# A change to a kernel

A Trainium2 kernel in Tile. Each change is traced through the code before it is run; then its result is given, and at the end why.

## The inputs

From the reference program:

~~~python
D_MODEL = 2048
BATCH = 1
SEQ = 512
DEPTH = 1
RW_HEADS = 16
RW_HEAD = 64
RW_DIM = RW_HEADS * RW_HEAD
DECAY_LORA = 96
ICLR_LORA = 96
GATE_LORA = 256
GN_EPS = 64e-5
ATT_HEADS = 16
ATT_KV_HEADS = 4
ATT_GROUP = ATT_HEADS // ATT_KV_HEADS
ATT_HEAD = 64
ATT_Q_DIM = ATT_HEADS * ATT_HEAD
ATT_KV_DIM = ATT_KV_HEADS * ATT_HEAD
WINDOW = 128
BLOCK = 128
D_FF = 5632
CONV_W = 3
RMS_EPS = 1e-6
NEG_BIG = -1e30
RW_SHIFT_COLS = 3 * RW_DIM + DECAY_LORA + ICLR_LORA + GATE_LORA
ATT_COLS = ATT_Q_DIM + 2 * ATT_KV_DIM
GATE_COLS = 2 * D_MODEL
IN_COLS = RW_SHIFT_COLS + ATT_COLS + GATE_COLS
kernel_name = "hybrid_rwkv7_swa_gated_convffn"
_drawn_inputs = setup_inputs
def setup_inputs(seed: int = 0) -> dict:
    key = jax.random.key(seed)
    ks = jax.random.split(key, 26)
    f32 = jnp.float32
    L = DEPTH
    nrm = lambda k, shape, s: jax.random.normal(k, shape, f32) * s
    return {
        "x": nrm(ks[0], (BATCH, SEQ, D_MODEL), 1.0),
        "norm1_g": 1.0 + nrm(ks[1], (L, D_MODEL), 0.02),
        "w_in": nrm(ks[2], (L, D_MODEL, IN_COLS), D_MODEL ** -0.5),
        "rw_mu": jax.random.uniform(ks[3], (L, RW_SHIFT_COLS), f32),
        "rw_w0": jax.random.uniform(ks[4], (L, RW_DIM), f32, -6.0, -1.0),
        "rw_w2": nrm(ks[5], (L, DECAY_LORA, RW_DIM), 0.1 * DECAY_LORA ** -0.5),
        "rw_a0": nrm(ks[6], (L, RW_DIM), 0.5),
        "rw_a2": nrm(ks[7], (L, ICLR_LORA, RW_DIM), ICLR_LORA ** -0.5),
        "rw_g2": nrm(ks[8], (L, GATE_LORA, RW_DIM), GATE_LORA ** -0.5),
        "rw_k_k": 0.85 + nrm(ks[9], (L, RW_DIM), 0.02),
        "rw_k_a": 1.0 + nrm(ks[10], (L, RW_DIM), 0.02),
        "rw_r_k": nrm(ks[11], (L, RW_HEADS, RW_HEAD), 0.1),
        "rw_gn_w": 1.0 + nrm(ks[12], (L, RW_DIM), 0.02),
        "rw_gn_b": nrm(ks[13], (L, RW_DIM), 0.02),
        "q_norm_g": 1.0 + nrm(ks[14], (L, ATT_HEAD), 0.02),
        "k_norm_g": 1.0 + nrm(ks[15], (L, ATT_HEAD), 0.02),
        "attn_sinks": nrm(ks[16], (L, ATT_HEADS), 0.5),
        "w_branch": nrm(ks[17], (L, RW_DIM + ATT_Q_DIM, D_MODEL), RW_DIM ** -0.5),
        "w_out": nrm(ks[18], (L, D_MODEL, D_MODEL), D_MODEL ** -0.5),
        "norm2_g": 1.0 + nrm(ks[19], (L, D_MODEL), 0.02),
        "w_up": nrm(ks[20], (L, D_MODEL, 2 * D_FF), D_MODEL ** -0.5),
        "conv_w": nrm(ks[21], (L, CONV_W, 2 * D_FF), CONV_W ** -0.5),
        "conv_b": nrm(ks[22], (L, 2 * D_FF), 0.02),
        "w_down": nrm(ks[23], (L, D_FF, D_MODEL), D_FF ** -0.5),
    }
def setup_inputs(seed=0):
    import zlib
    import numpy as np
    out = dict(_drawn_inputs(seed))
    spreads = {}
    factors = {'norm1_g': 4.031,
     'rw_w2': 64.0,
     'rw_k_k': 200.0,
     'rw_k_a': 8.0,
     'rw_gn_w': 200.0,
     'rw_gn_b': 200.0,
     'q_norm_g': 200.0,
     'k_norm_g': 200.0,
     'attn_sinks': 31.4,
     'norm2_g': 32.272,
     'conv_b': 32.296}
    for name, (base, spread) in spreads.items():
        noise = np.random.default_rng([zlib.crc32(name.encode()), seed]).standard_normal(out[name].shape)
        drawn = base * np.exp(spread * noise) if base else spread * noise
        out[name] = __import__('jax').numpy.asarray(drawn.astype(out[name].dtype))
    for name, factor in factors.items():
        out[name] = (out[name] * factor).astype(out[name].dtype)
    return out
~~~

## The kernel

This version passes the check below. Parts that the changes do not touch are left out, as marked.

~~~python
from contextlib import ExitStack
import concourse.bass as bass
import concourse.tile as tile
import numpy as np
from concourse import mybir
from concourse._compat import with_exitstack
F32 = mybir.dt.float32
F32R = mybir.dt.float32r
F16 = mybir.dt.float16
I32 = mybir.dt.int32
AF = mybir.ActivationFunctionType
ALU = mybir.AluOpType
AX = mybir.AxisListType
PSUM = bass.MemoryType.PSUM
DRAM = bass.MemoryType.DRAM
P = 128
S = 512
NT = S // P
HD = 64
C = 64
NCH = S // C
BLK = 128
WIN = 128
RMS_EPS = 1e-6
GN_EPS = 64e-5
SQE = float(np.exp(-0.5))
LEVELS = (1, 2, 4, 8, 16, 32)
SG = 4096.0
GATES_PER_PAIR = 3
# ... lines 30 to 54 left out
    def z_tiles(self):
        c = []
        for t in range(self.NKV):
            c += [self.c_ka + t * P, self.c_va + t * P]
        c += [self.c_q + t * P for t in range(self.NQ)]
        c += [self.c_wd, self.c_ad] + [self.c_gd + t * P for t in range(self.GL // P)]
        for p in range(self.NP):
            c += [getattr(self, "c_" + n) + p * P for n in "krv"]
        return c + [self.c_zr + t * P for t in range(2 * self.NK)]
CONST_PARTS = (
# ... lines 65 to 68 left out
CONST_AT = {}
# ... lines 70 to 73 left out
NCONST = _at
def shape_constants():
    out = np.zeros((P, NCONST), np.float32)
    def put(nm, a):
        o, n = CONST_AT[nm]
        out[:, o : o + n] = a
# ... lines 80 to 92 left out
    same = si // C == ti // C
# ... lines 94 to 101 left out
PROWS = {}
def param_rows(d):
    rows, at = {}, 0
    for nm, n in (
        ("mu", 3 * d.NP), ("a0", d.NP), ("k_k", d.NP), ("k_a", d.NP), ("r_k", d.NP), ("gn_w", d.NP),
        ("gn_b", d.NP), ("n1g", d.NK), ("n2g", d.NK), ("mugd", d.GL // P), ("muwd", 1), ("muad", 1),
        ("qg", 1), ("kg", 1),
    ):
        rows[nm] = at
        at += n
    assert at <= P
    return rows
@with_exitstack
def block_kernel(ctx: ExitStack, tc: tile.TileContext, d: Dims, a: dict, out: bass.AP):
    nc = tc.nc
    act, dve, pool, pe, sync = nc.scalar, nc.vector, nc.gpsimd, nc.tensor, nc.sync
    NK, NP, NQ, NKV, NF = d.NK, d.NP, d.NQ, d.NKV, d.NF
    const = ctx.enter_context(tc.tile_pool(name="const", bufs=1))
    dram = ctx.enter_context(tc.tile_pool(name="scratch", bufs=1, space=DRAM))
    o_rw_d = [dram.tile([P, S], F32, name=f"o_rw_d{p}") for p in range(NP)]
    o_at_d = dram.tile([d.QD, S], F32, name="o_at_d")
    gate_d = dram.tile([2 * d.D, S], F32, name="gate_d")
    x1_d = dram.tile([S, d.D], F32, name="x1_d")
    DH = d.D // 2
    NB = {"o": NK // 4, "dn": NF // 4}
    right_d = {w: [dram.tile([7, P, 2, S // 2], F32, name=f"h_{w}{j}") for j in range(n)] for w, n in NB.items()}
    sum_d = {w: {m: [dram.tile([2, P, DH], F32, name=f"{m}_{w}{j}") for j in range(n)] for m in ("s1", "s2", "s3", "s4")}
             for w, n in NB.items()}
    NPRE = 4
    up_d = {(f, n): dram.tile([P, DH], F32, name=f"{n}_u{f}") for f in range(NPRE) for n in ("s3", "s1", "P6", "P3")}
    ident = const.tile([P, P], F32, name="ident")
    sync.dma_start(ident, a["cst"][:, :P])
    ncv = 2 * NF
    par = const.tile([P, P + 4 * ncv], F32, name="par")
    abc = ExitStack()
    cstp = abc.enter_context(tc.tile_pool(name="cstp", bufs=1))
    cst = cstp.tile([P, NCONST - P], F32, name="cst")
    omu = cstp.tile([P, P], F32, name="omu")
    xd = a["x"]
    GF = 4
    BIG = max(NK * S, 4 * GF * S)
    big1 = abc.enter_context(tc.tile_pool(name="big1", bufs=1))
    wp = {"n": 0, "step": 3}
    for nm in ("raw", "hl"):
        wp[nm] = abc.enter_context(tc.tile_pool(name="w" + nm, bufs=4, reuse_waits="tile"))
    xin = ExitStack()
    p0 = xin.enter_context(tc.tile_pool(name="x0", bufs=1))
    xt = [p0.tile([P, d.D], F32, name=f"xi{t}") for t in range(NT)]
    for t in range(NT):
        sync.dma_start(xt[t], xd[t * P : (t + 1) * P])
    K = {nm: cst[:, o - P : o - P + n] for nm, (o, n) in CONST_AT.items() if o}
    PR = param_rows(d)
    pcol = par[:, :P]
    cw = par[:, P:].rearrange("p (j n) -> p j n", j=4)
    sinkb = cstp.tile([P, d.HQ], F32, name="sinkb")
    half = cstp.tile([P, 3, NP], F32, name="half")
    qgs = cstp.tile([P, 1], F32, name="qgs")
    def col(nm, i=0):
        return pcol[:, PR[nm] + i : PR[nm] + i + 1]
    def rsqrt_small(pl, ss, scale, eps, mx=None, tag="rq"):
        n = ss.shape[-1]
        tl = [pl.tile([P, 8], F32, name=f"{tag}{i}", tag=f"{tag}{i}", bufs=2)[:, :n] for i in range(3)]
        v, y, t = tl
        if mx is not None:
            dve.tensor_scalar(v, ss, mx, None, op0=ALU.max)
        else:
            dve.tensor_scalar(v, ss, scale, eps, op0=ALU.mult, op1=ALU.add)
        dve.tensor_scalar(t.bitcast(I32), v.bitcast(I32), 1, None, op0=ALU.logical_shift_right)
        dve.tensor_scalar(y.bitcast(I32), t.bitcast(I32), -1, 0x5F3759DF, op0=ALU.mult, op1=ALU.add)
        dve.tensor_scalar(v, v, -0.5, None, op0=ALU.mult)
        for _ in range(3):
            dve.tensor_tensor(t, y, y, op=ALU.mult)
            dve.tensor_tensor(t, t, v, op=ALU.mult)
            dve.scalar_tensor_tensor(y, t, 1.5, y, op0=ALU.add, op1=ALU.mult)
        return y
    pin = tc.keep_in_program_order
    def free(ins):
        return ins
    def split(hi, lo, src, pin=free):
        pin(act.activation(hi, src, AF.Copy))
        pin(dve.tensor_tensor(lo, src, hi.bitcast(F32) if hi.dtype == F32R else hi, op=ALU.subtract))
    def quarter(w, src, c):
        return sum_d[w][src][c] if isinstance(src, str) else a["w_" + w][src[0], src[1], 2 * c : 2 * c + 2]
    jobs, up_jobs = [], []
    for f in range(NPRE):
        w, t = a["w_up"][f], {n: up_d[f, n] for n in ("s3", "s1", "P6", "P3")}
        up_jobs += [(t["s3"], w[0, 0], w[1, 0]), (t["s1"], w[1, 0], w[1, 1]), (t["P6"], w[0, 0], t["s1"]),
                    (t["P3"], t["P6"], w[0, 1])]
    for w in ("o", "dn"):
        for kinds in (
# ... lines 192 to 194 left out
        ):
            jobs += [(sum_d[w][n][c][q], *(quarter(w, x, c)[q] for x in (first, second)))
                     for c in range(NB[w]) for q in range(2) for n, first, second in kinds]
    def sums_along():
        if not jobs:
            return lambda: None
        dst, first, second = jobs.pop(0)
        pin(sync.dma_start(dst, first, max_dma_last_dim=4096))
        return lambda: pool.dma_start(dst, second, accum_op=ALU.add, max_dma_last_dim=4096)
    def up_sum():
        if up_jobs:
            dst, *parts = up_jobs.pop(0)
            for i, src in enumerate(parts):
                pin(pool.dma_start(dst, src, accum_op=ALU.add if i else ALU.bypass, max_dma_last_dim=4096))
    def load_w(src):
        nk, ncol = src.shape[1:]
        n = nk * ncol
        raw = wp["raw"].tile([P, 512], F32, name="raw", tag="raw")[:, :n].rearrange("p (k c) -> p k c", c=ncol)
        wp["last"] = sync.dma_start(raw, src)
        hi = wp["hl"].tile([P, 512], F32R, name="whi", tag="whi")[:, :n].rearrange("p (k c) -> p k c", c=ncol)
        lo = wp["hl"].tile([P, 512], F32R, name="wlo", tag="wlo")[:, :n].rearrange("p (k c) -> p k c", c=ncol)
        act.activation(hi, raw, AF.Copy)
        dve.tensor_tensor(lo, raw, hi.bitcast(F32), op=ALU.subtract)
        wp["n"] += 1
        if wp["n"] % wp["step"] == 0:
            sums_along()()
        return hi, lo
    def project(acc, src, xhi, xlo, pre=()):
        nk = src.shape[1]
        for k0 in range(0, nk, 4):
            n = min(4, nk - k0)
            whi, wlo = pre[k0 // 4] if k0 // 4 < len(pre) else load_w(src[:, k0 : k0 + n])
            for j in range(n):
                k = k0 + j
                first, last = k == 0, k == nk - 1
                pe.matmul(acc, whi[:, j], xhi[:, k], start=first, stop=False)
                pe.matmul(acc, whi[:, j], xlo[:, k], start=False, stop=False)
                pe.matmul(acc, wlo[:, j], xhi[:, k], start=False, stop=last)
# ... lines 233 to 240 left out
    id16 = cstp.tile([P, P], F16, name="id16")
    def big(pl, nm, tag, dt=F32R):
        return pl.tile([P, BIG], dt, name=nm, tag=tag)
    def by_k(t, n=NK):
        return t[:, : n * S].rearrange("p (k s) -> p k s", s=S)
    pa = ExitStack()
    if True:
# ... lines 248 to 250 left out
        with tc.tile_pool(name="x0_ps", bufs=6, space=PSUM) as ps0:
            ssum = p0.tile([P, NT], F32, name="ssum")
            HT = NT // 2
            for h in range(2):
                for t in range(h * HT, (h + 1) * HT):
                    sq = p0.tile([P, d.D], F32, name="sqx", tag="sqx", bufs=1)
# ... lines 257 to 261 left out
            for h in range(2):
                hs = slice(h * HT * P, (h + 1) * HT * P)
                for k in range(NK):
                    ps = ps0.tile([P, HT * P], F32, name="ps_x", tag="x")
# ... lines 266 to 272 left out
        accp = pa.enter_context(tc.tile_pool(name="accA", bufs=3, space=PSUM, side="right", reuse_waits="tile"))
        def ztile(c0):
            acc = accp.tile([P, S], F32, name="acc", tag="acc")
            project(acc, zt[c0], xhi, xlo, first.pop(c0, ()))
            return acc
        gp = pa.enter_context(tc.tile_pool(name="gate", bufs=1, side="right"))
        gates = list(range(2 * NK))
        def emit_gate():
            if not gates:
                return
            i = gates.pop(0)
            acc = ztile(d.c_zr + i * P)
            g = gp.tile([P, S], F32, name="gt", tag="gt")
            act.activation(g, acc, AF.Tanh, scale=0.5)
            act.dma_start(gate_d[i * P : (i + 1) * P], g)
        def head_stats(ps, sq):
            dst = ps[:, 0 : 2 * NT].rearrange("p (h t) -> p t h", h=2)
            for t in range(NT):
                pe.matmul(dst[:, t], sq[:, t * P : (t + 1) * P], K["sel2"], start=True, stop=True)
        def head_rows(pl, ps, rs, tag="lg", bufs=1):
            pe.transpose(ps[0 : 2 * NT, 0:P], rs, ident)
            sm = pl.tile([2 * NT, P], F32, name="rsT", tag="rsT", bufs=2)
            dve.tensor_copy(sm, ps[0 : 2 * NT, 0:P])
            rd = dram.tile([2 * NT, P], F32, name="rsd", tag="rsd", bufs=4)
            sync.dma_start(rd, sm)
            rb = pl.tile([P, S], F32, name="rsb", tag=tag, bufs=bufs)
            src = rd.rearrange("(h t) c -> h (t c)", h=2)
            for h in range(2):
                sync.dma_start(rb[h * HD : (h + 1) * HD], src[h : h + 1].to_broadcast([HD, S]))
            return rb
        with ExitStack() as pt:
            ap_ = pt.enter_context(tc.tile_pool(name="att", bufs=1, reuse_waits="tile"))
            sps = pt.enter_context(tc.tile_pool(name="sc_ps", bufs=1, space=PSUM, reuse_waits="tile"))
            mps = pt.enter_context(tc.tile_pool(name="mi_ps", bufs=3, space=PSUM, reuse_waits="tile"))
            def small():
                return mps.tile([P, S], F32, name="mi", tag="mi")
            unscaled = []
            def finish():
                if unscaled:
                    dst, z, rb, then = unscaled.pop()
                    pin(dve.tensor_tensor(dst, z, rb, op=ALU.mult))
                    then()
            def qk_norm(acc, gain, dst, then=lambda: None):
                z = ap_.tile([P, S], F32, name="zq", tag="zq", bufs=3)
                dve.tensor_scalar(z, acc, gain, None, op0=ALU.mult)
                sq = ap_.tile([P, S], F32, name="sqq", tag="sqq", bufs=2)
                act.activation(sq, acc, AF.Square)
                ps = small()
                head_stats(ps, sq)
                rs = rsqrt_small(ap_, ps[:, 0 : 2 * NT], 1.0 / HD, RMS_EPS)
                rb = head_rows(ap_, small(), rs, bufs=2)
                finish()
                unscaled.append((dst, z, rb, then))
            NHK = d.KVD // HD
            kd = [ap_.tile([P, S], F32, name=f"kd{h}") for h in range(NHK)]
            vhl = ap_.tile([P, NT, NHK, 2, HD], F32R, name="vhl")
            for t in range(NKV):
                acc = ztile(d.c_ka + t * P)
                kn = ap_.tile([P, S], F32, name="kn", tag="kn", bufs=2)
                def copies(t=t, kn=kn):
                    for h in range(2):
                        for e in range(2):
                            act.dma_start(kd[2 * t + h][e * HD : (e + 1) * HD], kn[h * HD : (h + 1) * HD])
                qk_norm(acc, col("kg"), kn, copies)
                acc = ztile(d.c_va + t * P)
                vf = ap_.tile([P, S], F32, name="vf", tag="zq", bufs=3)
# ... lines 339 to 344 left out
            GQ = d.HQ // NHK
            def queries(g):
                qn = []
                for j in range(GQ // 2):
                    acc = ztile(d.c_q + (g * GQ // 2 + j) * P)
                    q = ap_.tile([P, S], F32, name=f"qn{j}", tag=f"qn{j}", bufs=2)
                    qk_norm(acc, qgs, q)
                    qn.append(q)
                return qn
            nxt = queries(0)
            for g in range(NHK):
# ... lines 356 to 361 left out
                oT = ap_.tile([P, GQ // 2, S], F32, name="oT", tag="oT", bufs=2)
                for n in range(NT):
# ... lines 364 to 366 left out
                    scp = [sps.tile([P, GQ // 2, 2 * BLK], F32, name=f"scp{e}", tag=f"scp{e}") for e in range(2)]
# ... lines 368 to 372 left out
                    sc = ap_.tile([P, GQ, 2 * BLK], F32, name="sc", tag="sc", bufs=2)
                    pr_ = ap_.tile([P, GQ, 2 * BLK], F32, name="pr", tag="pr", bufs=2)
# ... lines 375 to 378 left out
                    st = ap_.tile([P, 4, GQ], F32, name="st", tag="st", bufs=2)
# ... lines 380 to 392 left out
                    phl = [ap_.tile([P, 2, GQ, BLK], F32R, name=f"p{e}", tag=f"p{e}", bufs=2) for e in ("hi", "lo")]
# ... lines 394 to 405 left out
                    ol = ap_.tile([HD, S], F32, name="ol", tag="ol", bufs=2)
# ... lines 407 to 412 left out
        with ExitStack() as pr:
            lp = pr.enter_context(tc.tile_pool(name="lora", bufs=1, reuse_waits="tile"))
            zp_ = pr.enter_context(tc.tile_pool(name="zpad", bufs=1, reuse_waits="tile"))
            bd = pr.enter_context(tc.tile_pool(name="bd", bufs=1, reuse_waits="tile"))
            wk = pr.enter_context(tc.tile_pool(name="wk", bufs=1, reuse_waits="tile"))
            blk = pr.enter_context(tc.tile_pool(name="blk_ps", bufs=3, space=PSUM, reuse_waits="tile"))
            chn = pr.enter_context(tc.tile_pool(name="chn_ps", bufs=1, space=PSUM, reuse_waits="tile"))
            zpads = []
            for i in range(2):
                z = zp_.tile([P, S + 1], F32, name=f"zpad{i}")
                pool.memset(z[:, 0:1], 0.0)
                zpads.append(z)
            def shifted(acc, mucol, dst, i):
                z = zpads[i]
                act.activation(z[:, 1:], acc, AF.Identity, scale=pcol[:, mucol : mucol + 1])
                dve.scalar_tensor_tensor(dst, acc, omu[:, mucol : mucol + 1], z[:, 0:S], op0=ALU.mult, op1=ALU.add)
            def wtile(tag, bufs=1):
                return wk.tile([P, S], F32, name=tag, tag=tag, bufs=bufs)
            def bulk():
                return blk.tile([P, S], F32, name="bulk", tag="bulk")
            NG = d.GL // P
            thw = lp.tile([P, S], F32, name="thw")
            ads = lp.tile([P, 1 + NG, S], F32, name="ads")
# ... lines 436 to 442 left out
            adz = ads[:, 0]
            shifted(acc, PR["muad"], adz, 1)
            if d.AL < P:
                dve.memset(adz[d.AL : P], 0.0)
            for i in range(NG):
                acc = ztile(d.c_gd + i * P)
                t = wtile("lw")
                shifted(acc, PR["mugd"] + i, t, i % 2)
                act.activation(t, t, AF.Tanh, scale=0.5)
                dve.tensor_scalar(ads[:, 1 + i], t, 0.5, 0.5, op0=ALU.mult, op1=ALU.add)
            HV = ((0, C), (C, P))
            BAR = bd.tile([P, NCH, 2, 2, C], F32, name="BAR")
            BX, BKK = (bd.tile([P, NCH, P], F32, name=n) for n in ("BX", "BKK"))
            W2 = bd.tile([P, NCH, 4, C], F32, name="W2")
            AI = bd.tile([P, 2, NCH, P], F16, name="AI")
            BT = bd.tile([P, 2, NCH, P], F16, name="BT")
            AB, SV, UV = (bd.tile([P, NCH, 2, C], F32, name=n) for n in ("AB", "SV", "UV"))
            GY = bd.tile([P, NCH, 2, C], F32, name="GY")
            for h, (lo, hi) in enumerate(HV):
                ol, oh = HV[1 - h]
                pool.memset(BAR[ol:oh, :, h], 0.0)
                pool.memset(BX[lo:hi, :, ol:oh], 0.0)
                pool.memset(SV[lo:hi, 0, h], 0.0)
            Et = bd.tile([P, NCH, C + 1], F32, name="Et")
            pool.memset(Et[:, :, 0:1], 1.0)
            def r3(ap, c=C):
                return ap.rearrange("p (n c) -> p n c", c=c)
            def lora(ps, w, lo, hi):
                for i in range(lo, hi):
                    pe.matmul(ps, w[:, i], ads[:, i], start=i == lo, stop=i == hi - 1)
            def early(p):
                wl = lp.tile([P, 2 + NG, P], F32, name="wl", tag="wl", bufs=2)
                sync.dma_start(wl, a["lora"][p].rearrange("p (k c) -> p k c", c=P))
                w2, ag = wl[:, 0], wl[:, 1:]
                acc = ztile(d.c_k + p * P)
                kz = wtile("kz")
                shifted(acc, PR["mu"] + NP + p, kz, 0)
                kk = wtile("kk")
                dve.tensor_scalar(kk, kz, col("k_k", p), None, op0=ALU.mult)
                sq = wtile("lg")
                act.activation(sq, kk, AF.Square)
                ps = bulk()
                head_stats(ps, sq)
                rs = rsqrt_small(wk, ps[:, 0 : 2 * NT], None, None, mx=1e-24)
                rb = head_rows(wk, bulk(), rs, "lg")
                ps = bulk()
                for t in range(NT):
                    ts = slice(t * P, (t + 1) * P)
                    pe.matmul(ps[:, ts], thw[:, ts], w2, start=True, stop=True)
                lg = wtile("lw")
                act.activation(lg, ps, AF.Tanh, scale=0.5)
                dve.tensor_scalar(lg, lg, 1.0, None, op0=ALU.add)
                ps = bulk()
                for t in range(NT):
                    ts = slice(t * P, (t + 1) * P)
                    pe.matmul(ps[:, ts], lg[:, ts], K["tri"], start=True, stop=True)
                act.activation(Et[:, :, 1:], r3(ps), AF.Exp, scale=-0.5 * SQE)
                Ei = wtile("Ei")
                act.activation(Ei, ps, AF.Exp, scale=0.5 * SQE)
                ps = bulk()
                lora(ps, ag, 0, 1)
                ta = wtile("lw")
                act.activation(ta, ps, AF.Tanh, scale=0.5, bias=half[:, 0, p : p + 1])
                acc = ztile(d.c_r + p * P)
                rz = wtile("rz")
                shifted(acc, PR["mu"] + p, rz, 1)
                acc = ztile(d.c_v + p * P)
                vz = wtile("vz", 2)
                shifted(acc, PR["mu"] + 2 * NP + p, vz, 0)
                k2 = wtile("k2")
                dve.tensor_scalar(k2, ta, half[:, 1, p : p + 1], half[:, 2, p : p + 1], op0=ALU.mult, op1=ALU.add)
                dve.tensor_tensor(k2, k2, kz, op=ALU.mult)
                dve.tensor_scalar(ta, ta, 0.5, 0.5, op0=ALU.mult, op1=ALU.add)
                kb = kz
                pin(dve.tensor_tensor(kk, kk, rb, op=ALU.mult))
                dve.tensor_tensor(kb, kk, ta, op=ALU.mult)
                rk = wtile("lw")
                dve.scalar_tensor_tensor(rk, rz, col("r_k", p), k2, op0=ALU.mult, op1=ALU.mult)
                ps = bulk()
                pe.matmul(ps, K["bo"], rk, start=True, stop=True)
                bon = wtile("bon", 2)
                dve.tensor_tensor(bon, vz, ps, op=ALU.mult)
                return ag, Ei, kk, kb, k2, rz, vz, bon
            def late(p, st):
                ag, Ei, kk, kb, k2, rz, vz, bon = st
                Eex, Ein = Et[:, :, 0:C], Et[:, :, 1:]
                kb3, k23, Ei3, kk3, rz3 = (r3(x) for x in (kb, k2, Ei, kk, rz))
                for h, (lo, hi) in enumerate(HV):
                    ol, oh = HV[1 - h]
                    hs = slice(lo, hi)
# ... lines 533 to 536 left out
                ee = wk.tile([P, NCH], F32, name="ee", tag="ee")
                act.activation(ee, Et[:, :, C], AF.Copy)
                XIW = wk.tile([P, 4, NCH, C], F16, name="XIW", tag="rhl")
                X, IW = XIW[:, 0:2], XIW[:, 2].rearrange("p n (e c) -> p n e c", e=2)
                tt = wk.tile([P, NCH, C], F32, name="tt", tag="dd")
                HN = NCH // 2
                def mb(nm, n, h=None):
                    m = K[nm] if h is None else K[nm][h[0] : h[1]]
                    return m.unsqueeze(1).to_broadcast([m.shape[0], n, m.shape[-1]])
# ... lines 546 to 555 left out
                for g in range(2):
# ... lines 557 to 568 left out
                    at_ = wk.tile([P, HN, P], F32, name="at_", tag="at_")
# ... lines 570 to 593 left out
                HC = C // 2
                def mm3(ps, wt, both, hi):
                    for n in range(NCH):
                        pe.matmul(ps[:, n], wt[:, 0, n], both(n), start=True, stop=False)
                        pe.matmul(ps[:, n, 0], wt[:, 1, n], hi(n), start=False, stop=True)
                def halves(m, t):
                    return t.rearrange("p n (b w m) -> p n b w m", w=2, m=m)[:, :, :, 1]
                def level_sum():
                    return bulk().rearrange("p (n e c) -> p n e c", e=2, c=HC)
                def added(ps):
                    both = wk.tile([P, 2, NCH, HC], F32, name="tt", tag="dd")
                    tt, lo = both[:, 0], both[:, 1]
                    act.activation(lo, ps[:, :, 1], AF.Copy)
                    dve.tensor_tensor(tt, ps[:, :, 0], lo, op=ALU.add)
                    return tt
                for m in LEVELS[1:]:
# ... lines 610 to 631 left out
                    if not last:
                        act.activation(cols[0], tv, AF.Copy, scale=sc)
                        dve.scalar_tensor_tensor(cols[1], tv, sc, cols[0], op0=ALU.mult, op1=ALU.subtract)
                        ps = blk.tile([P, 2, NCH // 2, P], F16, name="bulk", tag="bulk")
# ... lines 636 to 644 left out
                for n in range(NCH):
                    ps = chn.tile([P, 2, C], F32, name="psG", tag="chn")
# ... lines 647 to 649 left out
                    ps = chn.tile([P, 2, C], F32, name="psU", tag="chn")
# ... lines 651 to 653 left out
                    if n % HN == 0:
                        s2 = chn.tile([P, HN, 2, C], F32, name="psS", tag="psS")
# ... lines 656 to 671 left out
                st = wk.tile([P, 2, NCH], F32, name="st", tag="st")
# ... lines 673 to 675 left out
                sq = wtile("gn")
# ... lines 677 to 681 left out
            def final(p, st):
                ag, bon, y = st
                ps = bulk().rearrange("p (t c) -> p t c", c=P)
                for t in range(NT):
                    pe.transpose(ps[:, t], y[:, t * P : (t + 1) * P], ident)
                yc = wtile("gn")
                dst = yc.rearrange("p (t w c) -> p t w c", w=2, c=C)
                for w, (rl, rh) in enumerate(HV):
                    for h, (lo, hi) in enumerate(HV):
                        ol, oh = HV[1 - h]
                        act.activation(dst[lo:hi, :, w], ps[rl:rh, :, ol:oh], AF.Copy)
                dve.tensor_scalar(yc, yc, col("gn_w", p), col("gn_b", p), op0=ALU.mult, op1=ALU.add)
                dve.tensor_tensor(yc, yc, bon, op=ALU.add)
                ps = bulk()
                lora(ps, ag, 1, 1 + NG)
                dve.tensor_tensor(yc, yc, ps, op=ALU.mult)
                pool.dma_start(o_rw_d[p], yc)
            st = early(0)
            for p in range(NP):
# ... lines 701 to 704 left out
                for _ in range(GATES_PER_PAIR * NK // 16):
                    emit_gate()
                    up_sum()
        xbs = ExitStack()
        xbp = xbs.enter_context(tc.tile_pool(name="xb", bufs=1, reuse_waits="tile"))
        tb = xbs.enter_context(tc.tile_pool(name="tb", bufs=4, reuse_waits="tile"))
        rhi, rlo = (xbp.tile([P, NP, S], F32R, name=f"r{e}") for e in ("hi", "lo"))
        with tc.tile_pool(name="ain", bufs=1, side="right", reuse_waits="tile") as ainp:
            ain = [ainp.tile([P, NQ // 2, S], F32, name=f"ain{i}") for i in range(2)]
            rin = [ainp.tile([P, S], F32, name=f"rin{i}") for i in range(NP)]
# ... lines 715 to 733 left out
    x1p = x1s.enter_context(tc.tile_pool(name="x1", bufs=1, side="right", reuse_waits="tile"))
    x1q = ExitStack()
    x1r = x1q.enter_context(tc.tile_pool(name="x1r", bufs=1, side="right", reuse_waits="tile"))
    xq = {(i, j): (x1r if (i, j) == (0, 1) else x1p).tile([P, NT // 2, DH], F32, name=f"x{i}{j}")
          for i in range(2) for j in range(2)}
    def x1(t, cs):
        i, j = cs.start // DH, t // (NT // 2)
        return xq[i, j][:, t % (NT // 2), cs.start - i * DH : cs.stop - i * DH]
    tcx = ExitStack()
    tcp = tcx.enter_context(tc.tile_pool(name="tcp", bufs=1, side="right", reuse_waits="tile"))
    KH = NK // 2
    TH = S // 2
    NQW = DH // S
    xyx = ExitStack()
    px = xyx.enter_context(tc.tile_pool(name="psX", bufs=1, space=PSUM, reuse_waits="tile"))
    RIGHT_AT = {"b11": 0, "b21": 1, "b22": 2, "t1": 3, "t3": 4, "t2": 5, "t4": 6}
    def factors(dst, even, odd, part, pin=free):
        h11, h12, h21, h22 = (x[:, j * TH : (j + 1) * TH] for x in (even, odd) for j in range(2))
        t1, t3, t2, t4 = (dst[:, i] for i in range(4))
        if part == 0:
            pin(dve.tensor_tensor(t1, h11, h12, op=ALU.subtract))
            pin(dve.tensor_tensor(t3, h22, h12, op=ALU.subtract))
        else:
            pin(dve.scalar_tensor_tensor(t2, t1, -1.0, h22, op0=ALU.mult, op1=ALU.subtract))
            pin(dve.scalar_tensor_tensor(t4, t2, -1.0, h21, op0=ALU.mult, op1=ALU.subtract))
    def store_factors(eng, w, pair, even, odd, tq, pin=free):
        c, q = divmod(pair, 2)
        dst = right_d[w][c]
        pin(eng.dma_start(dst[0, :, q], even[:, :TH]))
        pin(eng.dma_start(dst[1:3, :, q].rearrange("n p s -> p n s"), odd.rearrange("p (n s) -> p n s", s=TH)))
        pin(eng.dma_start(dst[3:7, :, q].rearrange("n p s -> p n s"), tq))
    hps = ExitStack()
    hp0 = hps.enter_context(tc.tile_pool(name="hhlC", bufs=2, side="right", reuse_waits="tile"))
    wp["step"] = 12
    with ExitStack() as pbb:
        accp = pbb.enter_context(tc.tile_pool(name="accB", bufs=4, space=PSUM, side="right", reuse_waits="tile"))
        mp = pbb.enter_context(tc.tile_pool(name="mt", bufs=2, side="right", reuse_waits="tile"))
        XC = NT * d.D // NK
        parts = ((rhi, rlo, 0, NP, 0), (ahi, alo, NP, NQ, 1))
# ... lines 773 to 775 left out
        for m, i in order:
            hi, lo, r0, n, gi = parts[i]
            second = m in g
            if not second:
                g[m] = tb.tile([P, 2, S], F32, name="gin", tag="gin")
# ... lines 781 to 786 left out
            acc = accp.tile([P, S], F32, name="acc", tag="acc")
# ... lines 788 to 796 left out
            if second:
                dve.tensor_tensor(g[m][:, 0], g[m][:, 0], g[m][:, 1], op=ALU.add)
                if m % 2:
                    mt = [g[m + e][:, 0] for e in (-1, 0)]
                    tq = mp.tile([P, 4, TH], F32, name="tq", tag="tq")
# ... lines 802 to 806 left out
    PRODUCTS = (
# ... lines 808 to 815 left out
    hlp = ctx.enter_context(tc.tile_pool(name="hlD", bufs=3, reuse_waits="tile"))
    rwp = ctx.enter_context(tc.tile_pool(name="rawD", bufs=6, reuse_waits="tile"))
    WC = KH * P
    def raw_tile(nm="raw", n=6):
        return rwp.tile([P, WC], F32, name=nm, tag=nm, bufs=n)
    def banks(pl, nm):
        return [[pl.tile([P, S], F32, name=f"{nm}{t}{q}") for q in range(NQW)] for t in range(NT // 2)]
    def fetch(w, i, c, pl, pin=free):
        hhi, hlo = (pl.tile([P, 2, TH], F32R, name=f"h{e}", tag=f"h{e}") for e in ("hi", "lo"))
        hr = pl.tile([P, 2, TH], F32, name="hraw", tag="hraw")
        pin(sync.dma_start(hr, right_d[w][c][RIGHT_AT[PRODUCTS[i][3]]]))
        return lambda: split(hhi, hlo, hr, pin), hhi, hlo
    def steps_of(w, i, acc, c, pl, got=None):
        _, start, src, _, _ = PRODUCTS[i]
# ... lines 830 to 832 left out
        for q in range(2):
            wr = raw_tile()
            sync.dma_start(wr, quarter(w, src, c)[q])
            whi, wlo = (hlp.tile([P, WC], F32R, name=f"w{e}", tag=f"w{e}") for e in ("hi", "lo"))
# ... lines 837 to 862 left out
    bqp = upx.enter_context(tc.tile_pool(name="bqA", bufs=1, reuse_waits="tile"))
    bq = {n: [bqp.tile([P, KH, TH], F32R, name=f"{n}{i}") for i in range(2)] for n in ("b11", "b21")}
    hp = hps.enter_context(tc.tile_pool(name="hhlO", bufs=3, reuse_waits="tile"))
    NCC = d.D // S
    ssp = tcp.tile([P, NT, NCC], F32, name="ssp")
    q11, q12, q21, q22 = (xq[i, j] for i in range(2) for j in range(2))
    tpx = ExitStack()
    def row_done(i, t, cc, cs):
        sq = sqp.tile([P, S], F32, name="sqc", tag="sqc", bufs=2)
        act.activation(sq, x1(t, cs), AF.Square, accum_out=ssp[:, t, cc : cc + 1])
        (act if i == 6 else pool).dma_start(x1_d[t * P : (t + 1) * P, cs], x1(t, cs))
    def norm_scale(h):
        ss = tcp.tile([P, NT // 2], F32, name=f"ss{h}")
        dve.reduce_sum(ss, ssp[:, 2 * h : 2 * h + 2], axis=AX.X)
        return rsqrt_small(tcp, ss, 1.0 / d.D, RMS_EPS)
    def normalise(h):
        r = norm_scale(h)
        for i in range(2):
            for t in range(NT // 2):
                part = xq[i, h][:, t]
                if t:
                    act.activation(part, part, AF.Copy, scale=r[:, t : t + 1])
                else:
                    dve.tensor_scalar(part, part, r[:, t : t + 1], None, op0=ALU.mult)
    def diagonals(h):
        r = norm_scale(h)
        dg = [tcp.tile([P, P], F32, name=f"dg{t}") for t in range(NT // 2)]
        for t in range(NT // 2):
            dve.tensor_scalar(dg[t], ident, r[:, t : t + 1], None, op0=ALU.mult)
        return dg
    def transposed(tps, i, q, dg=None):
        pss = []
        for k in range(KH):
            if k % 2 == 0:
                pss.append(tps.tile([P, 2, TH], F32, name="ps_t", tag="tp"))
# ... lines 898 to 911 left out
    def halves(t):
        return t.rearrange("p (a k) s -> p a (k s)", a=2)
    def high(n, q, pin=pin):
        pin(act.activation(halves(bq[n][0]), q, AF.Copy))
    def low(n, q, pin=pin):
        hi, lo = (halves(x) for x in bq[n])
        pin(dve.tensor_tensor(lo, q, hi.bitcast(F32), op=ALU.subtract))
    us = []
    dve.tensor_scalar(cw[:, 0:3, NF:], cw[:, 0:3, NF:], -1.0, None, op0=ALU.mult)
    class Block:
        def __init__(self, f):
            self.f, self.w, self.hl = f, {}, {}
            self.apart = 2 <= f < NPRE
        def load(self, n):
            f, w = self.f, self.w
            at = {"a11": (0, 0), "a12": (0, 1), "s3": (0, 0), "s1": (1, 0), "a22": (1, 1)}
            w[n] = raw_tile("a11", 2) if own(f, n) else raw_tile()
            sync.dma_start(w[n], up_d[f, n] if (f, n) in up_d else a["w_up"][(f, *at[n])])
            if n in ("s3", "s1") and f >= NPRE:
                pool.dma_start(w[n], a["w_up"][f, 1, int(n == "s1")], accum_op=ALU.add)
        def sums(self, n):
            w = self.w
            if n in ("P6", "P3") and self.f >= NPRE:
                t = w["a11"]
                pin(dve.tensor_tensor(t, t, w["s1" if n == "P6" else "a12"], op=ALU.add))
        def parts(self, n):
            t = self.w[{"P1": "a11", "P2": "a12", "P7": "s3", "P5": "s1", "Q4": "a22"}.get(n, n if self.f < NPRE else "a11")]
            hi, lo = (hlp.tile([P, WC], F32R, name=f"w{e}", tag=f"w{e}") for e in ("hi", "lo"))
            pin(act.activation(hi, t, AF.Copy))
            self.hl[n] = hi, lo
            return lambda: pin(dve.tensor_tensor(lo, t, hi.bitcast(F32), op=ALU.subtract))
        def mm(self, n):
            if n == "P1":
                x = ups.tile([P, S], F32, name="X", tag="X")
                self.X = x[:, :TH]
                self.Z = x[:, TH:] if self.f < NPRE else upy.tile([P, S], F32, name="Z", tag="Y")[:, :TH]
            if n == "P7":
                self.Y = upy.tile([P, S], F32, name="Y", tag="Y")[:, :TH]
# ... lines 950 to 959 left out
        def out(self, n):
            if n == "P7":
                return
            X, Y, Z = self.X, getattr(self, "Y", None), self.Z
            if n == "P1" and self.f < NPRE:
                self.t1 = up.tile([P, TH], F32, name="t1", tag="t1", bufs=NPRE)
# ... lines 966 to 988 left out
        def place(self):
            pin(act.activation(us[self.f % 2][:, 0, 2 : 2 + TH], self.t1, AF.Copy))
        def conv(self, part):
# ... lines 992 to 994 left out
            if part < 4:
# ... lines 996 to 998 left out
                if j == 0:
                    self.c = getattr(self, "c", {})
                    t = self.c[i] = upc.tile([P, S], F32, name=f"c{i}", tag=f"c{i}", bufs=3 - i)
# ... lines 1002 to 1010 left out
            else:
                if part == 5:
                    self.tq = upc.tile([P, 4, TH], F32, name="tq", tag="tq", bufs=2)
                factors(self.tq, B[f - 1].c[0], self.c[0], part - 5, pin)
        def keep(self):
            store_factors(act, "dn", self.f // 2, B[self.f - 1].c[0], self.c[0], self.tq, pin)
    B = [Block(f) for f in range(NF)]
    pre = range(NPRE)
    steps = [(f, n) for n in ("P1", "P2", "P7", "P6") for f in pre]
    steps += [(0, "P5"), (1, "P5"), (0, "Q4"), (0, "P3"), (1, "Q4"), (1, "P3")]
    steps += [(4, "P7"), (2, "P5"), (5, "P7"), (2, "Q4"), (3, "P5"), (2, "P3"), (3, "Q4"), (3, "P3")]
    steps += [(4, "P1"), (4, "P2"), (4, "P6"), (5, "P1"), (4, "P5"), (5, "P2"), (4, "Q4"), (4, "P3")]
    steps += [(5, "P6"), (6, "P7"), (5, "P5"), (6, "P1"), (5, "P3"), (5, "Q4")]
    steps += [(6, "P6"), (6, "P2"), (6, "P5"), (7, "P1"), (6, "Q4"), (6, "P3")]
    for f in range(7, NF):
        steps += [(f, n) for n in (("P7", "P6", "P2", "P5") if f + 1 < NF else ("P6", "P7", "P5", "P2"))]
        steps += [(f + 1, "P1")] if f + 1 < NF else []
        steps += [(f, "Q4"), (f, "P3")]
    queue, order = [], {x: i for i, x in enumerate(steps)}
    def own(f, n):
        return n in ("a11", "P6") and not 2 <= f < NPRE
    OF = {"P1": "a11", "P2": "a12", "P7": "s3", "P5": "s1", "Q4": "a22"}
    loads = []
    for at, (f, n) in enumerate(steps):
# ... lines 1035 to 1038 left out
    held = {True: [], False: []}
# ... lines 1040 to 1048 left out
    def issue_loads():
        while queue and (queue[0][2] is None or queue[0][2] in ready):
            f, n, _ = queue.pop(0)
            B[f].load(n)
    later = []
    def some_later(n):
        for _ in range(n):
            if later:
                later.pop(0)()
    def prep(i, n=1, split=False):
        if i < len(steps):
            f, nm = steps[i]
# ... lines 1061 to 1086 left out
    with tc.tile_pool(name="sqp", bufs=1, side="right", reuse_waits="tile") as sqp:
        yx = ExitStack()
        py = yx.enter_context(tc.tile_pool(name="psY", bufs=1, space=PSUM, side="right", reuse_waits="tile"))
        acc = {"X": banks(px, "X"), "Y": banks(py, "Y")}
        for i in range(len(PRODUCTS)):
            nm = PRODUCTS[i][0]
            last = i == len(PRODUCTS) - 1
            if last:
                yx.close()
                tps = tpx.enter_context(tc.tile_pool(name="tpD", bufs=4, space=PSUM, side="right", reuse_waits="tile"))
# ... lines 1097 to 1112 left out
    bqp = upx.enter_context(tc.tile_pool(name="bqB", bufs=1, reuse_waits="tile"))
    bq.update({n: [bqp.tile([P, KH, TH], F32R, name=f"{n}{i}") for i in range(2)] for n in ("b22", "t1", "t3", "t2", "t4")})
    up = upx.enter_context(tc.tile_pool(name="upw", bufs=1, side="left", reuse_waits="tile"))
    psx = ExitStack()
    ups = psx.enter_context(tc.tile_pool(name="upps", bufs=4, space=PSUM, reuse_waits="tile"))
# ... lines 1118 to 1128 left out
    pin(dve.tensor_tensor(q11, q11, q12, op=ALU.subtract))
# ... lines 1130 to 1133 left out
    pin(dve.tensor_tensor(q12, q22, q12, op=ALU.subtract))
# ... lines 1135 to 1145 left out
    upy = psx.enter_context(tc.tile_pool(name="uppy", bufs=4, space=PSUM, side="right", reuse_waits="tile"))
# ... lines 1147 to 1161 left out
    upu = upx.enter_context(tc.tile_pool(name="upu", bufs=1, side="left", reuse_waits="tile"))
    for i in range(2):
        u = upu.tile([P, 2, S + 2], F32, name=f"u{i}")
# ... lines 1165 to 1183 left out
    upc = upcx.enter_context(tc.tile_pool(name="upc", bufs=1, side="right", reuse_waits="tile"))
    hp0 = upcx.enter_context(tc.tile_pool(name="hhl0", bufs=1, side="right", reuse_waits="tile"))
# ... lines 1186 to 1195 left out
    def row_out(i, t, cc, cs):
        (sync if cc % 2 else act).dma_start(out[t * P : (t + 1) * P, cs], xa[:, t, cs])
    with ExitStack() as pd:
        pxy = pd.enter_context(tc.tile_pool(name="psD", bufs=1, space=PSUM, reuse_waits="tile"))
        acc = {n: banks(pxy, n) for n in "XY"}
        for i in range(len(PRODUCTS)):
            nm = PRODUCTS[i][0]
            for c in range(NB["dn"]):
                if i == 0 and c == 1:
# ... lines 1205 to 1209 left out
                    hp0 = pd.enter_context(tc.tile_pool(name="hhl", bufs=3, reuse_waits="tile"))
                    xp = pd.enter_context(tc.tile_pool(name="xacc", bufs=1, reuse_waits="tile"))
                    xa = xp.tile([P, NT, d.D], F32, name="xa")
# ... lines 1213 to 1216 left out
_INS = ["x", "w_in", "rw_w0", "rw_w2", "rw_a2", "rw_g2", "attn_sinks", "w_branch", "w_out", "w_up", "w_down"]
_ALL = _INS + [
# ... lines 1219 to 1226 left out
    def put(nm, x):
        x = np.asarray(x).reshape(-1)
        w = P if x.size % P == 0 else x.size
        rows[pr[nm] : pr[nm] + x.size // w, :w] = x.reshape(-1, w)
    mu, at = v["rw_mu"], 0
# ... lines 1232 to 1242 left out
    def tiles(w, cols):
        return np.stack([w[:, c : c + P].reshape(-1, P, P).transpose(1, 0, 2).reshape(P, -1) for c in cols])
    arrays["w_z"] = tiles(arrays.pop("w_in"), d.z_tiles())
    for nm, src in (("w_o", "w_out"), ("w_dn", "w_down")):
# ... lines 1247 to 1250 left out
    lora = np.zeros((d.NP, 2 + d.GL // P, P, P), np.float32)
    w2, w0, a2, g2 = (arrays.pop("rw_" + n) for n in ("w2", "w0", "a2", "g2"))
# ... lines 1253 to 1263 left out
def build(nc, arrays, d):
    aps = {
        k: nc.dram_tensor(f"in_{k}_dram", v.shape, mybir.dt.from_np(v.dtype), kind="ExternalInput").ap()
        for k, v in arrays.items()
    }
    out = nc.dram_tensor("out_0_dram", (S, d.D), F32, kind="ExternalOutput").ap()
    with tile.TileContext(nc) as tc:
        block_kernel(tc, d, aps, out)
def kernel(**inputs):
    import concourse.bacc as _bacc
    from concourse.bass_utils import run_bass_kernel_spmd as _run
    nc = _bacc.Bacc("TRN2", target_bir_lowering=False, num_devices=1)
    arrays, d = prepare(inputs)
    build(nc, arrays, d)
    r = _run(nc, [{f"in_{k}_dram": v for k, v in arrays.items()}], core_ids=[0])
    return r.results[0]["out_0_dram"].reshape(np.shape(inputs["x"]))
~~~

## The check

Each version is built for the chip and then run in the instruction-level simulator with its race detector on. The run must end, and the outputs must be finite and agree with the reference within bounds. A version can fail by a data race, a semaphore race, a deadlock, NaN or inf, wrong values, a read of memory that it has not written, or a refusal by the build. The simulator fills memory that was never written with NaN and refuses most reads of bytes that still belong to an earlier tile. Tile gives a tile its slot at its first write; tiles of one tag take their slots in the order in which the code first writes them, while other ready work may be reordered; a deadlock over slots is found when the kernel is built.

## Change 1, to the kernel above

~~~diff
--- before.py
+++ after.py
@@ -195,17 +195,12 @@
         ):
             jobs += [(sum_d[w][n][c][q], *(quarter(w, x, c)[q] for x in (first, second)))
                      for c in range(NB[w]) for q in range(2) for n, first, second in kinds]
-    def sums_along():
+    def sums_along(jobs=jobs):
         if not jobs:
             return lambda: None
         dst, first, second = jobs.pop(0)
         pin(sync.dma_start(dst, first, max_dma_last_dim=4096))
         return lambda: pool.dma_start(dst, second, accum_op=ALU.add, max_dma_last_dim=4096)
-    def up_sum():
-        if up_jobs:
-            dst, *parts = up_jobs.pop(0)
-            for i, src in enumerate(parts):
-                pin(pool.dma_start(dst, src, accum_op=ALU.add if i else ALU.bypass, max_dma_last_dim=4096))
     def load_w(src):
         nk, ncol = src.shape[1:]
         n = nk * ncol
@@ -432,7 +427,10 @@
                 return blk.tile([P, S], F32, name="bulk", tag="bulk")
             NG = d.GL // P
             thw = lp.tile([P, S], F32, name="thw")
-            ads = lp.tile([P, 1 + NG, S], F32, name="ads")
+            adz = lp.tile([P, S], F32, name="adz")
+            gdz = [lp.tile([P, NG, S], F32R, name=f"gd{e}") for e in ("hi", "lo")]
+            bor = lp.tile([P, P], F32R, name="bor")
+            dve.tensor_copy(bor, K["bo"])
             acc = ztile(d.c_wd)
             shifted(acc, PR["muwd"], thw, 0)
             act.activation(thw, thw, AF.Tanh)
@@ -440,7 +438,6 @@
                 dve.memset(thw[d.DL : P], 0.0)
             dve.memset(thw[d.DL : d.DL + 1], 1.0)
             acc = ztile(d.c_ad)
-            adz = ads[:, 0]
             shifted(acc, PR["muad"], adz, 1)
             if d.AL < P:
                 dve.memset(adz[d.AL : P], 0.0)
@@ -449,7 +446,8 @@
                 t = wtile("lw")
                 shifted(acc, PR["mugd"] + i, t, i % 2)
                 act.activation(t, t, AF.Tanh, scale=0.5)
-                dve.tensor_scalar(ads[:, 1 + i], t, 0.5, 0.5, op0=ALU.mult, op1=ALU.add)
+                dve.tensor_scalar(t, t, 0.5, 0.5, op0=ALU.mult, op1=ALU.add)
+                split(gdz[0][:, i], gdz[1][:, i], t)
             HV = ((0, C), (C, P))
             BAR = bd.tile([P, NCH, 2, 2, C], F32, name="BAR")
             BX, BKK = (bd.tile([P, NCH, P], F32, name=n) for n in ("BX", "BKK"))
@@ -467,13 +465,12 @@
             pool.memset(Et[:, :, 0:1], 1.0)
             def r3(ap, c=C):
                 return ap.rearrange("p (n c) -> p n c", c=c)
-            def lora(ps, w, lo, hi):
-                for i in range(lo, hi):
-                    pe.matmul(ps, w[:, i], ads[:, i], start=i == lo, stop=i == hi - 1)
             def early(p):
-                wl = lp.tile([P, 2 + NG, P], F32, name="wl", tag="wl", bufs=2)
+                wl = lp.tile([P, 2 + NG, P], F32, name="wl", tag="wl", bufs=1)
                 sync.dma_start(wl, a["lora"][p].rearrange("p (k c) -> p k c", c=P))
-                w2, ag = wl[:, 0], wl[:, 1:]
+                w2 = wl[:, 0]
+                ag = [lp.tile([P, NG, P], F32R, name=f"w{e}", tag=f"w{e}", bufs=2) for e in ("ghi", "glo")]
+                split(*ag, wl[:, 2:])
                 acc = ztile(d.c_k + p * P)
                 kz = wtile("kz")
                 shifted(acc, PR["mu"] + NP + p, kz, 0)
@@ -485,6 +482,7 @@
                 head_stats(ps, sq)
                 rs = rsqrt_small(wk, ps[:, 0 : 2 * NT], None, None, mx=1e-24)
                 rb = head_rows(wk, bulk(), rs, "lg")
+                sums_along(up_jobs)()
                 ps = bulk()
                 for t in range(NT):
                     ts = slice(t * P, (t + 1) * P)
@@ -500,12 +498,13 @@
                 Ei = wtile("Ei")
                 act.activation(Ei, ps, AF.Exp, scale=0.5 * SQE)
                 ps = bulk()
-                lora(ps, ag, 0, 1)
-                ta = wtile("lw")
+                pe.matmul(ps, wl[:, 1], adz, start=True, stop=True)
+                ta = wtile("at_")
                 act.activation(ta, ps, AF.Tanh, scale=0.5, bias=half[:, 0, p : p + 1])
                 acc = ztile(d.c_r + p * P)
                 rz = wtile("rz")
                 shifted(acc, PR["mu"] + p, rz, 1)
+                sums_along(up_jobs)()
                 acc = ztile(d.c_v + p * P)
                 vz = wtile("vz", 2)
                 shifted(acc, PR["mu"] + 2 * NP + p, vz, 0)
@@ -514,14 +513,17 @@
                 dve.tensor_tensor(k2, k2, kz, op=ALU.mult)
                 dve.tensor_scalar(ta, ta, 0.5, 0.5, op0=ALU.mult, op1=ALU.add)
                 kb = kz
+                rk = wtile("lw")
+                dve.scalar_tensor_tensor(rk, rz, col("r_k", p), k2, op0=ALU.mult, op1=ALU.mult)
+                rkl = [wk.tile([P, S], F32R, name=f"rk{e}", tag="rhl" if e else "dd") for e in range(2)]
+                split(*rkl, rk)
+                ps = bulk()
+                for e in range(2):
+                    pe.matmul(ps, bor, rkl[e], start=e == 0, stop=e == 1)
+                bon = wtile("bon", 2)
+                dve.tensor_tensor(bon, vz, ps, op=ALU.mult)
                 pin(dve.tensor_tensor(kk, kk, rb, op=ALU.mult))
                 dve.tensor_tensor(kb, kk, ta, op=ALU.mult)
-                rk = wtile("lw")
-                dve.scalar_tensor_tensor(rk, rz, col("r_k", p), k2, op0=ALU.mult, op1=ALU.mult)
-                ps = bulk()
-                pe.matmul(ps, K["bo"], rk, start=True, stop=True)
-                bon = wtile("bon", 2)
-                dve.tensor_tensor(bon, vz, ps, op=ALU.mult)
                 return ag, Ei, kk, kb, k2, rz, vz, bon
             def late(p, st):
                 ag, Ei, kk, kb, k2, rz, vz, bon = st
@@ -693,7 +695,9 @@
                 dve.tensor_scalar(yc, yc, col("gn_w", p), col("gn_b", p), op0=ALU.mult, op1=ALU.add)
                 dve.tensor_tensor(yc, yc, bon, op=ALU.add)
                 ps = bulk()
-                lora(ps, ag, 1, 1 + NG)
+                for i in range(NG):
+                    for j, (l, r) in enumerate(((0, 0), (0, 1), (1, 0))):
+                        pe.matmul(ps, ag[l][:, i], gdz[r][:, i], start=i + j == 0, stop=i == NG - 1 and j == 2)
                 dve.tensor_tensor(yc, yc, ps, op=ALU.mult)
                 pool.dma_start(o_rw_d[p], yc)
             st = early(0)
@@ -704,7 +708,6 @@
                 final(p, lt)
                 for _ in range(GATES_PER_PAIR * NK // 16):
                     emit_gate()
-                    up_sum()
         xbs = ExitStack()
         xbp = xbs.enter_context(tc.tile_pool(name="xb", bufs=1, reuse_waits="tile"))
         tb = xbs.enter_context(tc.tile_pool(name="tb", bufs=4, reuse_waits="tile"))
@@ -1018,7 +1021,7 @@
     pre = range(NPRE)
     steps = [(f, n) for n in ("P1", "P2", "P7", "P6") for f in pre]
     steps += [(0, "P5"), (1, "P5"), (0, "Q4"), (0, "P3"), (1, "Q4"), (1, "P3")]
-    steps += [(4, "P7"), (2, "P5"), (5, "P7"), (2, "Q4"), (3, "P5"), (2, "P3"), (3, "Q4"), (3, "P3")]
+    steps += [(4, "P7"), (2, "P5"), (5, "P7"), (2, "Q4"), (3, "P5"), (2, "P3"), (3, "P3"), (3, "Q4")]
     steps += [(4, "P1"), (4, "P2"), (4, "P6"), (5, "P1"), (4, "P5"), (5, "P2"), (4, "Q4"), (4, "P3")]
     steps += [(5, "P6"), (6, "P7"), (5, "P5"), (6, "P1"), (5, "P3"), (5, "Q4")]
     steps += [(6, "P6"), (6, "P2"), (6, "P5"), (7, "P1"), (6, "Q4"), (6, "P3")]
~~~

### Trace

1. Hunks in order.
 - `sums_along` gains a default argument `jobs=jobs`; `up_sum` is removed.
 - `ads` is split into `adz` (F32) and `gdz` (two F32R tiles); `bor` (F32R) is new, in pool `lp`.
 - The gate tanh result stays in `t` (tag `lw`) and is split into `gdz`.
 - `lora` is removed; `wl` goes from two slots to one; tags `wghi` and `wglo` have two slots each.
 - Two `sums_along(up_jobs)()` calls enter `early`.
 - `ta` moves from tag `lw` to `at_`; the bonus product moves before `kk*rb`, with its operand split into tags `dd` and `rhl`.
 - `final` multiplies the gates in three F32R products per i; the `up_sum()` call goes.
 - (3,Q4) and (3,P3) swap in `steps`.

2. Are all up sums still issued? `up_jobs` holds 4 jobs for each of `NPRE = 4` blocks, 16 in all. Formerly 3*16//16 = 3 calls per pair over NP = 8 pairs gave 24 chances. Now `early` has two calls. `st = early(0)` is printed; the remaining calls sit in lines 701 to 704, which are left out, but every pair needs its own `st`, so 8 calls. That gives 8*2 = 16, exact with no spare. The first pops s3 and s1 of block 0, the second pair P6 and P3 of block 0, and the last two are P6 and P3 of block 3. None is left unwritten.

3. Does the default argument catch the right list? The definition follows the loop that extends `jobs` with `+=`, so the bound object is the filled list. `pop(0)` acts on that same object. `load_w` still calls `sums_along()()` and is unaffected. Each `up_jobs` entry has three members, which fits `dst, first, second = jobs.pop(0)`.

4. The removed pinned pool copies took an order with them. The base write is now `pin(sync.dma_start(dst, first, ...))`, and the accumulate is on pool, unpinned. Can the accumulate overtake the base? The Trainium skill states that DMAs are ordered only by waiting on the completion semaphore, and that an accumulate beside another access of the same bytes loses data. Both DMAs name tile `dst`, so Tile records the write-after-write pair and emits the wait. P6 reads `t["s1"]` as its second source: a tracked read after s1's accumulate. P3's base copy reads `P6` on sync: tracked likewise. Only inputs and tiles are named, so no untracked access exists.

5. Could those waits close a cycle? Sync copying P3 waits for pool's accumulate into P6. That waits for sync's earlier P6 copy and pool's s1 accumulate, whose base is earlier still. Every edge points backwards in program order. Casting is not involved (F32 to F32), and the accumulate stays on GpSimd, the only engine the skill allows for it.

6. `wl` in one slot: who reads it late? Previously `ag = wl[:, 1:]` lived until `final(p)`, possibly after `early(p+1)`. Now its readers are `split(*ag, wl[:, 2:])`, the `w2` matmuls and `pe.matmul(ps, wl[:, 1], adz, ...)`, all inside `early(p)`. The pair held to `final` is `ag`, with two slots per tag: pair 0 slot 0, pair 1 slot 1, pair 2 slot 0 after `final(0)`. Pair 7 takes slot 1 after `final(5)`. Shapes: `wl[:, 2:]` is [P, 2, P], as is each `ag` tile.

7. Tag `at_`, one slot. `ta` is [P,512] F32, 2048 bytes; `at_` in `late` is [P,4,128] F32, 2048 bytes. `ta` is last read in `kb = kk*ta`, in `early`, before `late(p)` writes `at_`. For the last pair nothing follows. `early(p+1)`'s write waits for `late(p)`'s readers.

8. Tag `lw`: `lg` is read by the `tri` matmuls, then `rk` is written. With `ta` gone from that tag, moving `rk` before `kb` does not leave two live tiles there. If `ta` had stayed, `rk` would wait on a read issued later; the retagging removes it. `kk*rb` is pinned, but `rk` needs only `rz` and `k2`. The in-place `kb = kz` write follows `k2*kz`, so `kz` is still intact where read.

9. Tags `dd` and `rhl`: name `rk0` goes to `dd` (tt is 8*64*4 = 2048 bytes), `rk1` to `rhl` (XIW is 4*8*64*2 = 4096). Both 2048-byte tiles fit. They are read by two matmuls in `early`. Is a `late(p)` tile in these tags still live across `early(p+1)`? `y` passes to `final`, and its assignment lies in left-out lines; if it viewed one of these tags the new write would meet a slot still held. The printed tile after `st` is `sq` under `gn`. This stays undecided by printed lines.

10. Operands. `split` tests `hi.dtype == F32R` and bitcasts, so `lo` gets src minus rounded hi. `bor` is written by `dve.tensor_copy(bor, K["bo"])` before any `early`. In the bonus, start at e=0 and stop at e=1. In `final`, NG = 2: `i + j == 0` is true only for the first of six; stop at i=1, j=2. The products hi·hi, hi·lo, lo·hi match the scheme in `project`. Output is [P,512] F32, exactly one bank. Each pair of operands has one dtype. The bonus matrix is multiplied by hi and lo, so `rk` is not truncated, assuming `bo` holds exactly representable block ones; `shape_constants` is left out.

11. Gate content: `dve.tensor_scalar(t, t, 0.5, 0.5, ...)` in place, then `split` writes `gdz[..][:, i]` for i = 0 and 1, both halves. `t` in `lw` is freed after lo. `adz` keeps its tail memset.

12. Space in `lp`. Before: thw 2048 + ads 6144 + wl 4096 = 12288. After: 2048 + adz 2048 + gdz 8192 + bor 512 + wl 2048 + ag 4096 = 18944, growth 6656. Beside it: bd 51232, wk 26624 for thirteen [P,512] tiles plus about 9696, zpad about 4104, raw and hl 24576, gate 2048, two BIG tiles 65536, and small constants about 3400. That is about 206200 of about 212800, without `cst`. The parts that make up `NCONST` are left out, so the total cannot be formed; about 6.6 KB remain for it, some 1650 columns.

13. PSUM: no new tag; `bulk` keeps three slots, with each product consumed by an immediate read.

14. Step swap for block 3. Does Q4 after P3 misplace a start flag or an output? `loads` and `order` derive from `steps`, so load order follows. P3 reads `up_d[3,"P3"]` and Q4 reads `a22`, independent weights. Block 5 already runs (5,P3) then (5,Q4), but its Z has its own tile, while block 3's Z shares X's bank. `mm` and `out` are left out; the printed lines show no dependence of one on the other.

15. Weighing. No printed line carries a failure. The riskiest new access is `rk0`/`rk1` in tags shared with `late`; their readers end within `early`. The sums close by tracked tile dependencies and the count 16 = 16. Residual doubt rests on the unseen `out`/`mm` for the swap, `y`, and the size of `cst`. The forecast is a pass.

Verdict before the run: it passes the check (chance of passing: 78 in 100).

### Result

The version passed the check.

## Why change 1 passed

A near version deadlocked:

~~~text
DeadlockException: Deadlock detected!
Tile rk0_3257 (needed by I-3259, InstActivation from kernel.py::181) is waiting for a slot of tag 'lg' of pool 'wk' (bufs=1); all of that tag's slots are held by rsb_3069.
Tile wl_4875 (needed by I-4876, InstDMACopy from kernel.py::470) is waiting for a slot of tag 'wl' (without tag= or offset=, a tile's tag is its name) of pool 'lora' (bufs=1); all of that tag's slots are held by wl_3785.
Tile kz_3868 (needed by I-3870, InstTensorScalarPtr from kernel.py::423) is waiting for a slot of tag 'kz' (without tag= or offset=, a tile's tag is its name) of pool 'wk' (bufs=1); all of that tag's slots are held by kz_3035.
[cut]
~~~

From that version to this one:

~~~diff
--- before.py
+++ after.py
@@ -500,5 +500,5 @@
                 ps = bulk()
                 pe.matmul(ps, wl[:, 1], adz, start=True, stop=True)
-                ta = wtile("lw")
+                ta = wtile("at_")
                 act.activation(ta, ps, AF.Tanh, scale=0.5, bias=half[:, 0, p : p + 1])
                 acc = ztile(d.c_r + p * P)
@@ -515,7 +515,7 @@
                 kb = kz
                 rk = wtile("lw")
-                rkl = [wk.tile([P, S], F32R, name=f"rk{e}", tag="gn" if e else "lg") for e in range(2)]
+                dve.scalar_tensor_tensor(rk, rz, col("r_k", p), k2, op0=ALU.mult, op1=ALU.mult)
+                rkl = [wk.tile([P, S], F32R, name=f"rk{e}", tag="rhl" if e else "dd") for e in range(2)]
                 split(*rkl, rk)
-                dve.scalar_tensor_tensor(rk, rz, col("r_k", p), k2, op0=ALU.mult, op1=ALU.mult)
                 ps = bulk()
                 for e in range(2):
~~~

The easiest place to break was the bonus product, which now runs before `pin(dve.tensor_tensor(kk, kk, rb, op=ALU.mult))`. Any one-slot tag it requests must not hold a tile whose last reader comes later in the code and has to wait for the bonus product, as by that pin. This rule comes from the deadlock message together with the code.

In the near version `rk0` took tag `lg`. The message says that tag was "held by rsb_3069", which is `rb`. Its reader is the pinned product, written after the `split` that needs `rk0`. Likely the pin keeps that product behind the split's subtraction, and the subtraction reads `rk0`, so the ring closes. The `wl` and `kz` waits are likely tiles of later pairs queued behind it.

The passing version uses `tag="rhl" if e else "dd"`. These tags are otherwise written in `late`, and `rk0` and `rk1` are read only inside `early`.

Hunk 1 removes a similar wait. With `ta = wtile("lw")`, `rk` in `lw` would need a slot whose last reader, `dve.tensor_tensor(kb, kk, ta, op=ALU.mult)`, comes later. The message does not name `lw`, and that change alone was not run. Hunk 2 also writes `rk` before `split` reads it. The first kernel placed both `kk` and `kb` products before `rk`.

On a chip. No chip run of this version is shown, and a pass in the simulator leaves that open.

The trace in hindsight. The forecast was right. Step 8 came closest to the deciding point: it saw that `ta` left in `lw` would make `rk` "wait on a read issued later". Step 9 found that the readers of `dd` and `rhl` stay in `early`, but did not ask about `rb`, which still occupies `lg` until the pinned `kk*rb` product, now after the bonus product; that is the hold the near run reports.

The recounts hold: 16 jobs against 16 calls, 12288 and 18944 bytes in `lp`, 51232 in `bd`.

Steps 2, 9, 10, 12 and 14 rested partly on left-out lines. The pass settles, for the simulator, the doubts about `y`, the size of `cst`, the `bo` values and the P3/Q4 swap.

To carry over. When a computation moves ahead of a pinned instruction and takes slots in one-slot tags, list for each tag the tile holding it and check that the holder's last reader comes before the new request.
